# A change to a kernel

A Trainium2 kernel in raw Bass. Each change is traced through the code before it is run; then its result is given, and at the end why.

## The inputs

From the reference program:

~~~python
D_MODEL = 1024
BATCH = 1
SEQ = 256
DEPTH = 2
CTX_LEN = 256
GRID_W = 64
EPS = 1e-6
SSM_WIDTH = 512
SSM_GROUP = 16
SSM_GROUPS = SSM_WIDTH // SSM_GROUP
SSM_STATE = 64
DT_MIN = 0.001
DT_MAX = 0.1
RET_WIDTH = 512
RET_HEADS = 4
RET_HEAD_DIM = RET_WIDTH // RET_HEADS
RET_CHUNK = 128
ROPE_BASE = 10000.0
PEER_HEADS = 8
PEER_NKEYS = 128
PEER_EXPERTS = PEER_NKEYS * PEER_NKEYS
PEER_DKEY = 128
PEER_TOPK = 16
PEER_BLOCK = 128
IN_COLS = SSM_WIDTH + 4 * RET_WIDTH + 2 * D_MODEL
IN_SPLITS = (SSM_WIDTH, SSM_WIDTH + RET_WIDTH, SSM_WIDTH + 2 * RET_WIDTH,
             SSM_WIDTH + 3 * RET_WIDTH, SSM_WIDTH + 4 * RET_WIDTH,
             SSM_WIDTH + 4 * RET_WIDTH + D_MODEL)
kernel_name = "hybrid_s5_retention_peer_diffusion_trunk"
~~~

The reference program's inputs, by name, type and shape:

~~~text
x: float32 [1, 256, 1024]
c: float32 [1, 1024]
ctx: float32 [1, 256, 1024]
c_ctx: float32 [1024]
w_mod: float32 [2, 1024, 6144]
b_mod: float32 [2, 6144]
norm1_g: float32 [2, 1024]
norm2_g: float32 [2, 1024]
w_in: float32 [2, 1024, 4608]
ssm_B_re: float32 [2, 32, 64, 16]
ssm_B_im: float32 [2, 32, 64, 16]
ssm_C_re: float32 [2, 32, 16, 64]
ssm_C_im: float32 [2, 32, 16, 64]
ssm_D: float32 [2, 512]
ssm_lam_re_f: float32 [2, 32, 64]
ssm_lam_im_f: float32 [2, 32, 64]
ssm_log_dt_f: float32 [2, 32]
ssm_lam_re_b: float32 [2, 32, 64]
ssm_lam_im_b: float32 [2, 32, 64]
ssm_log_dt_b: float32 [2, 32]
w_ssm_glu: float32 [2, 512, 2048]
ret_decay_f: float32 [2, 4]
ret_decay_b: float32 [2, 4]
w_ret_up: float32 [2, 512, 1024]
w_out: float32 [2, 1024, 1024]
peer_w_q: float32 [2, 1024, 1024]
peer_sub_keys: float32 [2, 8, 2, 128, 64]
peer_u: float32 [2, 16384, 1024]
peer_v: float32 [2, 16384, 1024]
final_norm_g: float32 [1024]
~~~

## The kernel

This version passes the check below. Parts that the changes do not touch are left out, as marked.

~~~python
import math
from contextlib import ExitStack
import concourse.bass as bass
import numpy as np
from concourse import mybir
P = 128
DM = 1024
KD = DM // P
CTX, SEQ = 256, 256
TL = CTX + SEQ
DEPTH = 2
SSM = 512
# ... lines 13 to 15 left out
GRID_W = 64
EPS = 1e-6
NH, NK, TOPK = 8, 128, 16
CANDS = TOPK + (TOPK - 1) * TOPK // 2
HALF = 64
RING = 4
SLOT = 2048
MOD_UNITS = 24
FRONT_UNITS = 6
DIST_UNIT = 1
S5_ITER = 4
MERGE_UNITS, OUT_UNITS, WQ_UNITS = 8, 4, 4
# ... lines 28 to 36 left out
C_SEL = 658
C_POW, C_DIAG = 660, 677
C_PAIR = 693
C_N = 757
# ... lines 41 to 43 left out
N_BMOD, N_G, N_FG, N_LAM, N_DEC, N_D, N_C = 0, 96, 128, 136, 328, 344, 360
N_N = 376
# ... lines 46 to 54 left out
STAGES = [("mod", 0, 0)]
for _l in range(DEPTH):
    STAGES += [("norm1", _l, 0), ("front", _l, 0), ("s5", _l, 0), ("ret", _l, 0), ("merge", _l, 0)]
    for _h in ((1, 0) if _l < DEPTH - 1 else (1,)):
        STAGES += [("norm2", _l, _h), ("route", _l, _h)]
    STAGES += [("gates", _l, 0), ("experts", _l, 0)]
# ... lines 61 to 66 stand in the diff
    return NK if l < DEPTH - 1 else NK // 2
# ... lines 68 to 75 stand in the diff
        out[st] = base
        base += units_of(st)
# ... lines 78 to 80 left out
for _st in STAGES:
    X_COUNT[_st] = _n
    _n += OUT_UNITS if _st[0] == "merge" else _st[0] == "experts"
# ... lines 84 to 100 left out
        self.eng, self.sem, self.n, self.extra = eng, sem, 0, None
    def value(self):
        return self.n if self.extra is None else self.extra + self.n
    def link(self, ins):
        self.mark(ins)
        self.eng.wait_ge(self.sem, self.value())
# ... lines 107 to 114 left out
def build_program(nc, a, until=None):
    stages = STAGES if until is None else STAGES[:until]
    ctx = ExitStack()
    with ctx:
        def sb(name, shape, dt=F32, on=ctx):
            return on.enter_context(nc.sbuf_tensor(name, shape, dt))
        def sem(name):
            return ctx.enter_context(nc.semaphore(name))
# ... lines 123 to 128 left out
        ehi = sb("ehi", [P, 4, DM], F32R)
        cst = sb("cst", [P, C_N])
        par = sb("par", [P, N_N])
        s5p = sb("s5p", [P, 6, LANES])
        lg = sb("lg", [P, DEPTH * 2 * RH])
        modT = sb("modT", [P, DEPTH, 6, KD, 2])
        gain = sb("gain", [P, DEPTH, 2, KD, 2])
        lend = ExitStack()
        ring = sb("ring", [P, RING, SLOT], on=lend)
        lend.close()
        elo = sb("elo", [P, RING, SLOT], F32R)
# ... lines 140 to 145 stand in the diff
        kT = sb("kT", [P, RH, TL], on=mix)
# ... lines 147 to 154 stand in the diff
        sub = ExitStack()
        sq1 = sb("sq1", [P, KD, TL], on=sub)
        sb("rows_space", [P, 3 * DM], on=sub)
        rs1 = sb("rs1", [P, TL], on=sub)
        sub.close()
        sub = ExitStack()
        pw = sb("pw", [P, 2, NG, 17], on=sub)
        r8 = sb("r8", [P, NG], on=sub)
        scr = sb("scr", [P, 4, TL], on=sub)
        phase = sb("phase", [P, NG, 17], on=sub)
        tab = sb("tab", [P, 2, 8, NC], on=sub)
        qk = sb("qk", [P, 2, 8, P], on=sub)
        gk = sb("gk", [P, 2, 8, 9 * 16], on=sub)
# ... lines 168 to 173 stand in the diff
        unat = pj[:, 20:24, :].rearrange("p a b -> p (a b)").rearrange("p (g r c) -> p g r c", r=4, c=16)
        ynat = gst[:, 1, :, :].rearrange("p g c -> p (g c)").rearrange("p (t c) -> p t c", t=T8)
        pmag = tab[:, :, :, :].rearrange("p a g c -> p (a g c)")[:, 0:NG * 17].rearrange("p (a b) -> p a b", b=17)
        sub.close()
        sub = ExitStack()
        decay = sb("decay", [P, RH, 2, 512], on=sub)
        dtmp = sb("dtmp", [P, RH, 512], on=sub)
        sd = sb("sd", [P, 2, 6, 256], on=sub)
        oT = sb("oT", [P, RH, TL], on=sub)
        osq = sb("osq", [P, RH, TL], on=sub)
        sub.close()
        sub = ExitStack()
# ... lines 186 to 192 left out
        first = ExitStack()
# ... lines 194 to 196 left out
        first = ExitStack()
# ... lines 198 to 227 left out
        mrow1 = sb("mrow1", [P, 6 * DM], on=over)
# ... lines 229 to 246 left out
        cond1 = sb("cond1", [P, KD, 32], on=over)
# ... lines 248 to 254 left out
        over.close()
        peer.close()
        ps = ctx.enter_context(nc.psum_tensor("ps", [P, 8, 512], F32))
# ... lines 258 to 262 left out
        x_low_back, x_half_back, x_back = sem("x_low_back"), sem("x_half_back"), sem("x_back")
        stored = sem("stored")
# ... lines 265 to 270 stand in the diff
        k_ps, k_copied, kbar_ready, k_out, m_in = (
            sem("k_ps"), sem("k_copied"), sem("kbar_ready"), sem("k_out"), sem("m_in"))
# ... lines 273 to 308 left out
        def arrived(eng, u, i=None, per=0):
            n = 16 * (u // RING + 1)
            eng.wait_ge(unit_in[u % RING], n if i is None else i * (16 * per // RING) + n)
        def unit_used(eng, u, i=None, per=0):
            n = u // RING + 1
            eng.wait_ge(used[u % RING], n if i is None else i * (per // RING) + n)
        def slot(u, k, n):
            return ring[:, u % RING, 0:k * n].rearrange("p (k n) -> p k n", n=n)
        CREDIT = {s.name: n for s, n in ((mod_row, 4), (gate_ready, 4), (gate_ps, 4), (w_ready, 2))}
        def count(eng, s, n):
            eng.wait_ge(s, n + CREDIT[s.name])
# ... lines 320 to 330 left out
        def _(sp):
            sp.dma_start(cst[:, :], a["consts"]).then_inc(const_in, 16)
            sp.dma_start(par[:, :], a["params"]).then_inc(const_in, 16)
            sp.dma_start(xT[:, :, :], a["x_t"]).then_inc(const_in, 16)
            def load(u, src, i=None, per=0):
                n = u // RING
                if i is None:
                    if n >= 1:
                        sp.wait_ge(used[u % RING], n)
                else:
                    sp.wait_ge(used[u % RING], i * (per // RING) + n)
                w = src.shape[-1]
                sp.dma_start(ring[:, u % RING, 0:w], src).then_inc(unit_in[u % RING], 16)
            def stream(u, src, count):
                head = RING if u < RING else 0
                for k in range(head):
                    load(u + k, src[k])
                turns_ = (count - head) // RING
                with sp.Fori(0, turns_) as i:
                    for k in range(RING):
                        load(u + head + k, src[bass.ds(i * RING + (head + k), 1)].rearrange("o p n -> (o p) n"), i, RING)
            for st in stages:
# ... lines 353 to 362 stand in the diff
                    def taps(i):
                        n = 4 * l + i
# ... lines 365 to 368 left out
                        for b in range(T8):
                            src = scratch.rearrange("(j r) g x -> r g j x", j=4)[0:16, :, :, 16 * b:16 * b + P]
                            dst = mk[16 * b:16 * b + 16, :, :].rearrange("p (g j) x -> p g j x", g=2)
                            sp.dma_start(dst, src).then_inc(m_in, 16)
                    load(u, a["s5_bc"][l, 0])
# ... lines 374 to 377 left out
                    for i in range(1, S5_ITER):
# ... lines 379 to 381 left out
                        if i + 1 < S5_ITER:
                            load(u + 4 * i + 4, a["s5_bc"][l, i + 1])
                        load(u + 4 * i + 3, a["w_side"][l, 3 * i + 2])
                elif kind == "ret":
                    load(u, a["dist"])
                elif kind == "merge":
                    stream(u, a["w_merge"][l], MERGE_UNITS)
                    stream(u + MERGE_UNITS, a["w_out"][l], OUT_UNITS)
                elif kind == "route":
                    stream(u, a["w_q"][l], WQ_UNITS)
                    if h == 1:
# ... lines 393 to 400 stand in the diff
                        load(e + k, a["experts"][l, k])
                    with sp.Fori(0, dense_tokens(l) // 16) as i:
                        for b in range(2):
                            count(sp, gate_ready, i * 4 + (gb + 2 * b + 2))
                            sp.dma_start(a["gate_scratch"][bass.ds(i * 2 + b, 1)].rearrange("o p n t -> (o p) n t"),
                                         spill[:, b, :, :]).then_inc(spill_out[b], 16)
                elif kind == "experts" and l < DEPTH - 1:
                    back = a["gate_scratch"].rearrange("m p n t -> p m n t")
                    def turns(first, n):
# ... lines 410 to 428 left out
        def _(pool):
            for st in stages:
# ... lines 431 to 441 left out
                elif kind == "experts":
                    gn, first = gathers_before(l), NK - gathers(l)
                    pool.wait_ge(gidx_ready, l + 1)
                    if l == DEPTH - 1:
                        for t_ in (gidx, gval):
                            pool.dma_start(t_[0:HALF, first:NK], t_[HALF:P, 0:NK - first]).then_inc(shift_in, 16)
# ... lines 448 to 457 left out
                    pool.wait_ge(a_ready, units_before(st) + NK)
# ... lines 459 to 463 left out
        def _(pe):
            pe.wait_ge(const_in, 48)
            def mm(out, w, x, start, stop, **k):
                return pe.matmul(out, w, x, start=start, stop=stop, **k)
            def norm_mean(st, sqb, w):
                n = norms_before(st)
                for k in range(KD):
# ... lines 471 to 493 stand in the diff
                u = BASE[st]
# ... lines 495 to 502 stand in the diff
                    norm_mean(st, sq2, 256)
                elif kind == "final":
# ... lines 505 to 517 stand in the diff
                                        pe.wait_ge(h_ready, KD * norms_before(("norm1", l, 0)) + c + 1)
                                    rows = (hT[:, c, 3 - t:TL:4]
                                            if k < 2 else hT[:, c, t * P:(t + 1) * P])
                                    last = mm(ps[:, b + t // 2, (t % 2) * 256:(t % 2) * 256 + 256],
                                              rows, wide[:, c, :], c == 0, c == KD - 1)
                        else:
# ... lines 524 to 530 stand in the diff
                    pe.wait_ge(proj_out, 18 * l + FRONT_UNITS)
                    def chunks(i):
                        n = 4 * l + i
                        pe.wait_ge(ys_ready, max(n - 1, 0))
                        for g in range(8):
                            for h_ in range(2):
                                rows = unat[:, 8 * i + g, :, :].rearrange("p r c -> p (r c)")
                                last = mm(ps[HALF * (1 - h_):HALF * (1 - h_) + HALF, 7, NC * g:NC * g + NC], rows,
# ... lines 539 to 596 left out
                    def side(k, i):
                        v = u + 4 * i + 1 + k
                        arrived(pe, v)
                        pe.wait_ge(proj_out, 18 * l + FRONT_UNITS + 3 * i + max(k - 1, 0))
                        b = 2 * (k % 2)
                        w = slot(v, 2 * KD, P)
                        for j in range(2):
                            for c in range(KD):
                                last = mm(ps[:, b + j, 0:w_], w[:, j * KD + c, :], hT[:, c, lo:hi],
                                          c == 0, c == KD - 1)
                        last.then_inc(used[v % RING], 1)
# ... lines 608 to 613 stand in the diff
                        ahead = i + 1 < S5_ITER
                        drive(i)
# ... lines 616 to 630 left out
                elif kind == "ret":
# ... lines 632 to 667 left out
                    def means(half):
                        pe.wait_ge(osq_ready, 2 * l + half + 1)
# ... lines 670 to 675 left out
                elif kind == "merge":
# ... lines 677 to 680 left out
                    def products(j, parts):
                        w = slot(u + j, 12, P)
                        for part in parts:
                            src = gT if part == 2 else uT
# ... lines 685 to 687 left out
                        if 2 in parts:
                            last.then_inc(used[(u + j) % RING], 1)
# ... lines 690 to 700 left out
                    for j in range(OUT_UNITS):
# ... lines 702 to 710 left out
                        last.then_inc(used[v % RING], 1)
                elif kind == "route":
                    p = passes_before(st)
                    def queries(k):
                        arrived(pe, u + k)
                        if k >= 2:
                            pe.wait_ge(qr_ready, WQ_UNITS * p + k - 1)
# ... lines 718 to 724 left out
                        last.then_inc(used[(u + k) % RING], 1)
                    def scores(k):
                        pe.wait_ge(qr_ready, WQ_UNITS * p + k + 1)
                        if k >= 2:
                            pe.wait_ge(score_ready, WQ_UNITS * p + k - 1)
                        for tb in range(2):
                            for j in range(2):
                                last = mm(ps[:, 2 + 2 * (k % 2) + tb, j * 256:j * 256 + 256],
# ... lines 733 to 736 left out
                    for k in range(1, WQ_UNITS):
                        queries(k)
                        scores(k - 1)
                    scores(WQ_UNITS - 1)
                    pe.wait_ge(score_ready, WQ_UNITS * (p + 1))
# ... lines 742 to 748 stand in the diff
                        for k in range(3):
                            last = pe.transpose(ps[:, tb, k * P:(k + 1) * P], pick[:, tb, k, :], ident)
# ... lines 751 to 767 left out
                elif kind == "experts":
# ... lines 769 to 785 left out
                    def down(k, i):
# ... lines 787 to 801 left out
                        last.then_inc(used[v % RING], 1)
# ... lines 803 to 831 left out
        def _(act):
# ... lines 833 to 854 left out
            def mod_rows(u, row, first, n, bank):
                with act.Fori(0, n // RING) as i:
                    for k in range(RING):
                        unit_used(act, u + k, i, RING)
                        act.activation(row[:, bass.ds(i * (256 * RING) + 256 * (first + k), 256)],
                                       ps[:, bank + k, 0:256], ACT.Copy).then_inc(mod_row, 1)
            for st in stages:
                kind, l, h = st
                u = BASE[st]
                if kind == "mod":
                    own.link(act.activation(par[:, N_C:N_C + 16], par[:, N_C:N_C + 16], ACT.Silu))
                    filled(cond0, 1)
                    squares(("norm1", 0, 0), hT, 0, TL)
                    own.link(act.activation(lg[:, :], par[:, N_DEC:N_DEC + 16], ACT.Exp))
                    own.link(act.activation(lg[:, :], lg[:, :], ACT.Copy, scale=-1.0))
                    act.activation(sp_(S_DT), par[:, N_LAM + 128:N_LAM + 192], ACT.Exp).then_inc(s5_lam, 1)
                    act.wait_ge(s5_angle, 1)
                    act.activation(sp_(S_R), sp_(S_LR), ACT.Exp)
                    act.activation(sp_(S_SIN), sp_(S_T1), ACT.Sin)
# ... lines 874 to 880 stand in the diff
                        act.wait_ge(x_back, 16 * passes_done(st))
                        squares(st, sq1, 0, TL)
# ... lines 883 to 892 left out
                elif kind == "front":
                    act.wait_ge(pow_arg, l + 1)
                    own.link(act.activation(pw[:, 0, :, :], phase[:, :, :], ACT.Abs))
                    act.activation(pw[:, 0, :, :], pw[:, 0, :, :], ACT.Sin, scale=-TWO_PI_IN, bias=cst[:, C_HPI:C_HPI + 1])
                    act.activation(pw[:, 1, :, :], phase[:, :, :], ACT.Sin, scale=TWO_PI_IN)
# ... lines 898 to 904 stand in the diff
                            if k < 2:
                                dst = unat[:, 16 * k:16 * k + 16, :, :].rearrange("p g r c -> p r g c")
                                src = src.rearrange("p r (g c) -> p r g c", c=16)
                            else:
                                dst = vN[:, :, (k - 2) * 256:(k - 1) * 256]
# ... lines 910 to 915 stand in the diff
                    def tables(i):
# ... lines 917 to 921 left out
                        act.activation(cos, cos, ACT.Sin, scale=-TWO_PI_IN,
                                       bias=cst[:, C_HPI:C_HPI + 1])
                        act.activation(tab[:, 1, :, :].rearrange("p g (a b) -> p (g a) b", b=16), phase[:, :, 0:16], ACT.Sin, scale=TWO_PI_IN
                                       ).then_inc(table_ready, 1)
                    def weights_out(i, c):
                        n = 4 * l + i
                        act.wait_ge(w_ps, 2 * n + c + 1)
                        act.activation(wk[:, c, :, :].rearrange("p g x -> p (g x)"),
                                       ps[:, 4:6, :].rearrange("p b x -> p (b x)"), ACT.Copy).then_inc(w_copied, 1)
                    def taps_out(i):
# ... lines 932 to 934 left out
                        src = ps[:, 6, :].rearrange("p (g x) -> p g x", g=2)[:, :, 0:240]
                        act.activation(kbar[:, :, :], src, ACT.Copy).then_inc(k_copied, 1)
# ... lines 937 to 949 left out
                    def columns_out(i):
                        n = 4 * l + i
                        act.wait_ge(yt_ps, n + 1)
                        act.activation(uT[:, i, :].rearrange("p (c t) -> p c t", t=T8),
                                       ps[:, 7, :].rearrange("p (t c) -> p c t", t=T8), ACT.Copy).then_inc(ys_ready, 1)
                    def side_out(k, i):
                        unit_used(act, u + 4 * i + 1 + k)
                        b = 2 * (k % 2)
                        act.activation(pj[:, 6 * i + 2 * k:6 * i + 2 * k + 2, lo:hi], ps[:, b:b + 2, 0:w_],
                                       ACT.Copy).then_inc(proj_out, 1)
# ... lines 960 to 981 left out
                elif kind == "ret":
# ... lines 983 to 991 left out
                    def copied(hd):
                        act.wait_ge(o_ps, l * RH + hd + 1)
                        act.activation(oT[:, hd, lo:hi], ps[:, 6 + hd % 2, lo:hi], ACT.Copy).then_inc(o_copied, 1)
                    def squared(half):
                        act.wait_ge(o_copied, RH * l + 2 * half + 2)
                        s_ = slice(2 * half, 2 * half + 2)
                        act.activation(osq[:, s_, lo:hi], oT[:, s_, lo:hi], ACT.Square).then_inc(osq_ready, 1)
                    def deviation(half):
                        act.wait_ge(omean_ready, 2 * l + half + 1)
# ... lines 1001 to 1021 left out
                elif kind == "route":
                    p = passes_before(st)
                    def scores_out(k):
                        act.wait_ge(score_out, WQ_UNITS * p + k + 1)
                        b = 2 + 2 * (k % 2)
                        act.activation(sc[:, :, 4 * k:4 * k + 4, :].rearrange("p t a n -> p t (a n)"), ps[:, b:b + 2, :],
                                       ACT.Copy).then_inc(score_ready, 1)
                    if l == DEPTH - 1:
                        act.wait_ge(h_ready, KD * (norms_before(("norm2", l, h)) + 1))
                        act.activation(h2d[:, :, :].rearrange("p c (s t) -> p c s t", s=2),
                                       h2T[:, :, 192:256].unsqueeze(2).to_broadcast([P, KD, 2, 64]), ACT.Copy
                                       ).then_inc(h2d_ready, 1)
                    for k in range(WQ_UNITS):
                        unit_used(act, u + k)
                        act.activation(qrT[:, 2 * k:2 * k + 2, :],
                                       ps[:, k % 2, :].rearrange("p (a b) -> p a b", a=2), ACT.Copy).then_inc(qr_ready, 1)
                        if k:
                            scores_out(k - 1)
                    scores_out(WQ_UNITS - 1)
# ... lines 1041 to 1047 stand in the diff
                    idxT = peer_tiles(l)[1]
                    if l == DEPTH - 1:
                        act.activation(h2n[:, :], ps[:, 4:6, :].rearrange("p b d -> p (b d)"), ACT.Copy)
                        act.activation(idxT[:, :, 0:P], ps[:, 0, 0:3 * P].rearrange("p (k t) -> p k t", k=3), ACT.Copy)
                        act.activation(idxT[:, :, P:192], ps[:, 1, 0:3 * P].rearrange("p (k t) -> p k t", k=3)[:, :, 0:64],
                                       ACT.Copy).then_inc(pick_col, 1)
                    elif h:
                        act.activation(idxT[:, :, 0:256].rearrange("p k (b t) -> p b k t", b=2),
                                       ps[:, 0:2, 0:3 * P].rearrange("p b (k t) -> p b k t", k=3), ACT.Copy
# ... lines 1057 to 1061 left out
                elif kind == "gates":
                    gb, ng = groups_before(st), dense_tokens(l) // 4
                    _, idxT, gate, _, _, _ = peer_tiles(l)
                    def columns(n):
                        count(act, gate_ps, gb + n + 2)
                        b, m = 4 + n % 4, n // 2
                        src = ps[:, b:b + 2, :].rearrange("p b (t n) -> p n b t", n=NK)
                        if l:
                            dst = gate[:, :, 4 * n:4 * n + 8].rearrange("p n (b t) -> p n b t", b=2)
                            act.activation(dst, src, ACT.Copy).then_inc(gate_ready, 2)
# ... lines 1072 to 1088 left out
                elif kind == "experts":
                    ub = units_before(st)
                    actT = peer_tiles(l)[3]
                    def u_high(k, i):
# ... lines 1093 to 1095 left out
                        act.activation(ehi[:, k % 2, :], ring[:, (u + k) % RING, 0:DM], ACT.Copy).then_inc(uhi_ready, 1)
# ... lines 1097 to 1105 left out
                    def gathered(n, i):
                        act.wait_ge(dot_ready, i * turn + (gn + n + 1))
                        at, from_ = bass.ds(i * turn + n, 1), bass.ds(i * turn + (n + NK - gathers(l)), 1)
                        own.link(act.activation(ga[:, at], ga[:, at], ACT.Gelu))
                        act.activation(gw[:, at], ga[:, at], ACT.Copy, scale=gval[:, from_]).then_inc(gw_ready, 1)
# ... lines 1111 to 1131 left out
                    for tb in range((dense_tokens(l) + P - 1) // P):
                        act.activation(yout[:, tb, :], ps[:, 2 * tb:2 * tb + 2, :], ACT.Copy).then_inc(y_copied, 1)
        @block.vector
        def _(dve):
# ... lines 1136 to 1144 left out
            def normed(st, rs, w, dst, lo, gains, done):
                if st != ("norm1", 0, 0):
                    inverted(st, rs, w)
                for k in range(KD):
                    for hf in range(w // 256):
                        side = hf if w > 256 else lo // CTX
                        s_ = slice(hf * 256, hf * 256 + 256)
# ... lines 1152 to 1169 stand in the diff
                kind, l, h = st
                u = BASE[st]
                if kind == "mod":
                    v.memset(cond0[:, :, :], 0.0).then_inc(cond_zero, 1)
                    v.memset(zeros[:, :], 0.0)
                    lr, li = par[:, N_LAM:N_LAM + 64], par[:, N_LAM + 64:N_LAM + 128]
# ... lines 1176 to 1195 left out
                    link(v.tensor_scalar(sp_(S_COS), sp_(S_COS), -1.0, None, ALU.add))
                    link(v.tensor_tensor(sp_(S_T0), lr, lr, ALU.mult))
                    link(v.tensor_tensor(sp_(S_T1), li, li, ALU.mult))
                    link(v.tensor_tensor(sp_(S_T0), sp_(S_T0), sp_(S_T1), ALU.add))
# ... lines 1200 to 1202 left out
                    link(v.tensor_tensor(sp_(S_T0), sp_(S_T0), sp_(S_T1), ALU.add))
                    link(v.tensor_tensor(sp_(S_BR), sp_(S_T0), sp_(S_T2), ALU.mult))
                    link(v.tensor_tensor(sp_(S_T0), sp_(S_SIN), lr, ALU.mult))
                    link(v.tensor_tensor(sp_(S_T1), sp_(S_COS), li, ALU.mult))
# ... lines 1207 to 1213 stand in the diff
                    normed(st, rs2, 256, h2T, CTX * h, lambda k, s: gain[:, l, 1, k, s:s + 1], h_scaled)
                    dve.wait_ge(h_ready, KD * (norms_before(st) + 1))
# ... lines 1216 to 1219 left out
                elif kind == "final":
                    normed(st, rs2, 256, fout, CTX, lambda k, s: par[:, N_FG + k:N_FG + k + 1], fin_ready)
                elif kind == "front":
                    lanes = slice(l * NG, (l + 1) * NG)
                    kk = cst[:, C_POW:C_POW + 17].unsqueeze(1).to_broadcast([P, NG, 17])
                    wide = lambda k: s5p[:, k, lanes].unsqueeze(2).to_broadcast([P, NG, 17])
# ... lines 1226 to 1246 left out
                elif kind == "s5":
# ... lines 1248 to 1266 left out
                    def kernel_in(i):
# ... lines 1268 to 1280 left out
                        v.tensor_tensor(q1, q1, x1, ALU.add).then_inc(q_ready, 1)
# ... lines 1282 to 1304 left out
                    def skip(i):
                        n = 4 * l + i
                        dve.wait_ge(k_copied, n + 1)
                        for g2 in range(2):
# ... lines 1309 to 1311 left out
                            last.then_inc((used[(u + 4 * i) % RING], kbar_ready)[g2], 1)
# ... lines 1313 to 1358 left out
                elif kind == "ret":
# ... lines 1360 to 1373 left out
                    v.tensor_tensor(decay[:, :, 1, :], decay[:, :, 1, :], dtmp[:, :, :], ALU.add).then_inc(used[u % RING], 1)
                    for j, src in enumerate((qT, kT)):
# ... lines 1376 to 1381 left out
                        v.tensor_tensor(src[:, :, CTX:TL], src[:, :, CTX:TL], oT[:, :, 0:256], ALU.add).then_inc(roped, 1)
                        dve.wait_ge(roped, 2 * l + j + 1)
                    scale = P ** -0.5
                    for hd in range(RH):
                        b = 3 * (hd % 2)
                        dve.wait_ge(score_ps, l * RH + hd + 1)
                        if hd == 0:
                            unit_used(dve, u)
                        if hd >= 2:
                            dve.wait_ge(o_ps, l * RH + hd - 1)
                        for g, (bank, which) in enumerate(((0, 1), (1, 0), (2, 0))[:3 if lo == 0 else 2]):
                            last = v.scalar_tensor_tensor(
                                sd[:, hd % 2, 2 * g:2 * g + 2, :].rearrange("p a t -> p (a t)"), ps[:, b + bank, :],
                                scale, decay[:, hd, which, :], ALU.mult, ALU.mult)
                        last.then_inc(sd_ready, 1)
                    for half in range(2):
                        s_ = slice(2 * half, 2 * half + 2)
                        dve.wait_ge(ostd_ready, 2 * l + half + 1)
# ... lines 1400 to 1405 stand in the diff
                    lo, hi = layer_width(l)
                    w_ = hi - lo
                    for j in range(MERGE_UNITS):
                        dve.wait_ge(sg_ready, KD * l + j + 1)
                        unit_used(dve, u + j)
# ... lines 1411 to 1413 left out
                        v.tensor_tensor(mT[:, j, 0:w_], mt1[:, j % 2, 0:w_], mt2[:, j % 2, 0:w_], ALU.add).then_inc(m_ready, 1)
                    for j in range(OUT_UNITS):
                        unit_used(dve, u + MERGE_UNITS + j)
# ... lines 1417 to 1424 left out
                elif kind == "route":
                    p = passes_before(st)
                    if next_mod(st) is not None:
                        v.memset(cond1[:, :, :], 0.0).then_inc(cond_zero, 1)
                    streams = [(tb, s_) for tb in range(2) for s_ in range(2)]
                    for hd in range(NH + 1):
                        key, sums = hd < NH, hd > 0
                        if key and hd % 2 == 0:
                            dve.wait_ge(score_ready, WQ_UNITS * p + hd // 2 + 1)
# ... lines 1434 to 1488 left out
                    link(v.tensor_reduce(ssum[:, :], b3, AX_X, ALU.add))
                    link(v.reciprocal(ssum[:, :], ssum[:, :]))
                    for tb in range(2):
                        last = v.tensor_tensor(pick[:, tb, 2, :].rearrange("p (k h) -> p h k", h=NH), best[:, tb, :, :],
                                               ssum[:, NH * tb:NH * tb + NH].unsqueeze(2).to_broadcast([P, NH, TOPK]),
                                               ALU.mult)
                    last.then_inc(pick_ready, 1)
                    if not h or l == DEPTH - 1:
                        dve.wait_ge(pick_ready, p + 1)
                        v.tensor_copy(gval[:, :], pick[:, 1, 2, :])
                        link(v.scalar_tensor_tensor(place[:, 0:P], pick[:, 1, 0, :], float(NK), pick[:, 1, 1, :],
# ... lines 1500 to 1507 stand in the diff
                    dve.wait_ge(pick_col, routes_by(l))
                    dve.wait_ge(x_held, 16 * (l + 1))
                    for n in range(dense_tokens(l) // 4):
                        g, k = n % 4, 4 * n + 3
                        count(dve, gate_ps, gb + n - 3)
                        v.tensor_tensor(hot[:, g, 1, 0:3, :], iota.unsqueeze(1).to_broadcast([P, 3, P]),
                                        idxT[:, 1, 4 * n:4 * n + 3].unsqueeze(2).to_broadcast([P, 3, P]), ALU.is_equal
# ... lines 1515 to 1520 left out
                elif kind == "experts":
# ... lines 1522 to 1532 left out
                    def dot(n, i):
                        gather_arrived(dve, l, n, i)
                        at = bass.ds(i * per + n, 1)
# ... lines 1536 to 1538 left out
                    def add_row(n, i):
# ... lines 1540 to 1542 left out
                        at = bass.ds(i * per + n, 1)
# ... lines 1544 to 1604 left out
def constants():
# ... lines 1606 to 1631 left out
    for d in range(P):
        at = (t // GRID_W if d < 64 else t % GRID_W).astype(np.float32) * freqs[d % 32]
# ... lines 1634 to 1647 left out
    out["w_mod"] = tiles(f("w_mod"), 1, 256).reshape(L, MOD_UNITS, P, 2048)
    w_in = f("w_in")
    u, q, k, v, g, gs, gr = np.split(w_in, [512, 1024, 1536, 2048, 2560, 3584], axis=2)
    out["w_front"] = np.concatenate([tiles(np.concatenate([u, v], 2), 1, 256).reshape(L, 4, P, 2048),
                                     tiles(k, 2).reshape(L, 2, P, 2048)], 1)
# ... lines 1653 to 1709 left out
~~~

## The check

Each version is built for the chip and then run in the instruction-level simulator with its race detector on. The run must end, and the outputs must be finite and agree with the reference within bounds. A version can fail by a data race, a semaphore race, a deadlock, NaN or inf, wrong values, a read of memory that it has not written, or a refusal by the build. The simulator fills memory that was never written with NaN and refuses most reads of bytes that still belong to an earlier tile. The race detector takes semaphore waits and drains, with what follows from them, as order. Queue order serves between TensorE's matmuls and transposes, except in the row-tile case below; on another engine it does not order a compute instruction's write after an earlier compute instruction's read, whatever the distance. It also counts as data races, when nothing orders them, two engines on one PSUM bank and 32-partition quadrant, reads included; two matmuls from different row tiles of one tiling mode into one bank and quadrant; and two Pool instructions in which different Q7 cores both read or both write the same 16 partitions, the cores being counted from each operand's start partition. A wait on an engine's compute instruction covers its earlier compute instructions. Most reads of SBUF or PSUM bytes last written under another tensor's name are refused, padding included.

## Change 1, to the kernel above

~~~diff
--- before.py
+++ after.py
@@ -61,6 +61,14 @@
 STAGES += [("final", 0, 1)]
 def next_mod(stage):
     return {("route", 0, 1): 0, ("route", 0, 0): 1}.get(stage)
+EARLY, LATE = 2 * MOD_UNITS // 6, 3 * MOD_UNITS // 6
+LAST = MOD_UNITS - EARLY - LATE
+def front_at(l, k):
+    return 3 * k if l == 0 else k
+def late_at(m):
+    return 3 * (m // 2) + 1 + m % 2
+def last_mod(stage):
+    return LAST if stage == ("route", 0, 1) else 0
 def dense_tokens(l):
     return 384 if l < DEPTH - 1 else 192
 def gathers(l):
@@ -68,8 +76,8 @@
 def gathers_before(l):
     return sum(gathers(m) for m in range(l))
 def units_of(stage):
-    return {"mod": MOD_UNITS, "front": FRONT_UNITS, "s5": 4 * S5_ITER, "ret": DIST_UNIT,
-            "merge": MERGE_UNITS + OUT_UNITS, "route": WQ_UNITS + MOD_UNITS // 2 * (next_mod(stage) is not None), "experts": NK}.get(stage[0], 0)
+    return {"mod": EARLY, "front": FRONT_UNITS + LATE * (stage[1] == 0), "s5": 4 * S5_ITER, "ret": DIST_UNIT,
+            "merge": MERGE_UNITS + OUT_UNITS, "route": WQ_UNITS + last_mod(stage) + MOD_UNITS // 2 * (next_mod(stage) is not None), "experts": NK}.get(stage[0], 0)
 def first_units():
     base, out = 0, {}
     for st in STAGES:
@@ -140,6 +148,8 @@
         zeros = sb("zeros", [P, P])
         mix = ExitStack()
         mcst = sb("mcst", [P, M_N], on=mix)
+        cond0 = sb("cond0", [P, KD, 32], on=mix)
+        mcol = sb("mcol", [P, 48], on=mix)
         hT = sb("hT", [P, KD, TL], on=mix)
         uT = sb("uT", [P, CT, TL], on=mix)
         vN = sb("vN", [P, TL // P, SSM], on=mix)
@@ -147,8 +157,7 @@
         pj = sb("pj", [P, 24, TL], on=mix)
         qT, gT, gsT, grT = pj[:, 0:4, :], pj[:, 4:8, :], pj[:, 8:16, :], pj[:, 16:24, :]
         sub = ExitStack()
-        mrow0 = sb("mrow0", [P, 6 * DM], on=sub)
-        cond0 = sb("cond0", [P, KD, 32], on=sub)
+        mrow0 = sb("mrow0", [P, 2 * DM], on=sub)
         s5w = sb("s5w", [P, 9, LANES], on=sub)
         s5k = sb("s5k", [P, LANES], I32, on=sub)
         sub.close()
@@ -168,6 +177,9 @@
         wk = sb("wk", [P, 2, 8, P], on=sub)
         kbar = sb("kbar", [P, 2, 240], on=sub)
         mk = sb("mk", [P, 8, P], on=sub)
+        late = ExitStack()
+        mrowL = sb("mrowL", [P, 3 * DM], on=late)
+        late.close()
         u2 = sb("u2", [P, 2, 8, NC], on=sub)
         gst = sb("gst", [P, 2, 8, NC], on=sub)
         hx = sb("hx", [P, 2, 8, NC], on=sub)
@@ -265,6 +277,7 @@
         used = [sem(f"used{s}") for s in range(RING)]
         dve_own, act_own = sem("dve_own"), sem("act_own")
         cond_zero, cond_ready, mod_row, mod_col, mod_done = sem("cond_zero"), sem("cond_ready"), sem("mod_row"), sem("mod_col"), sem("mod_done")
+        mod_out = sem("mod_out")
         s5_lam, s5_angle, s5_trig = sem("s5_lam"), sem("s5_angle"), sem("s5_trig")
         pow_arg, pow_trig = sem("pow_arg"), sem("pow_trig")
         q_ready, g_ready, w_ps, w_copied = sem("q_ready"), sem("g_ready"), sem("w_ps"), sem("w_copied")
@@ -353,10 +366,13 @@
                 kind, l, h = st
                 u = BASE[st]
                 if kind == "mod":
-                    stream(u, a["w_mod"][0], MOD_UNITS)
+                    stream(u, a["w_mod"][0, 0:EARLY], EARLY)
                 elif kind == "front":
                     for k in range(FRONT_UNITS):
-                        load(u + k, a["w_front"][l, k])
+                        load(u + front_at(l, k), a["w_front"][l, k])
+                        if l == 0:
+                            for m in (2 * k, 2 * k + 1):
+                                load(u + late_at(m), a["w_mod"][0, EARLY + m])
                     sp.wait_ge(h_ready, KD * (norms_before(("norm1", l, 0)) + 1))
                     sp.dma_start(mcst[:, :], a["mixer_consts"]).then_inc(mcst_in, 16)
                 elif kind == "s5":
@@ -393,8 +409,10 @@
                         sp.wait_ge(h_ready, KD * (norms_before(("norm2", l, h)) + 1))
                         sp.dma_start(keys[:, :, :], a["keys"][l]).then_inc(keys_in, 16)
                     half = next_mod(st)
+                    if last_mod(st):
+                        stream(u + WQ_UNITS, a["w_mod"][0, EARLY + LATE:MOD_UNITS], LAST)
                     if half is not None:
-                        stream(u + WQ_UNITS, a["w_mod"][l + 1, MOD_UNITS // 2 * half:MOD_UNITS // 2 * (half + 1)], MOD_UNITS // 2)
+                        stream(u + WQ_UNITS + last_mod(st), a["w_mod"][l + 1, MOD_UNITS // 2 * half:MOD_UNITS // 2 * (half + 1)], MOD_UNITS // 2)
                 elif kind == "gates" and l < DEPTH - 1:
                     gb, e = groups_before(st), BASE[("experts", l, 0)]
                     for k in range(RING):
@@ -471,23 +489,24 @@
                     pe.wait_ge(sq_ready, KD * n + k + 1)
                     last = mm(ps[:, 7, 0:w], cst[:, C_ONES_D:C_ONES_D + P], sqb[:, k, :], k == 0, k == KD - 1)
                 last.then_inc(mean_ready, 1)
+            def mod_row_of(v, n, bank, cond, i=0):
+                arrived(pe, v, i, RING)
+                count(pe, mod_row, i * RING + (n - 3))
+                w = slot(v, KD, 256)
+                for half in range(2):
+                    for j in range(4):
+                        c = 2 * j + half
+                        last = mm(ps[32 * j:32 * j + 32, bank, 0:256], cond[:, c, :], w[:, c, :], half == 0, half == 1)
+                last.then_inc(used[v % RING], 1)
             def mod_rows(u, l, first, n, bank, cond):
                 with pe.Fori(0, n // RING) as i:
                     for k in range(RING):
-                        v = u + k
-                        arrived(pe, v, i, RING)
-                        count(pe, mod_row, i * RING + (l * MOD_UNITS + first + k - 3))
-                        w = slot(v, KD, 256)
-                        for half in range(2):
-                            for j in range(4):
-                                c = 2 * j + half
-                                last = mm(ps[32 * j:32 * j + 32, bank + k, 0:256], cond[:, c, :], w[:, c, :],
-                                          half == 0, half == 1)
-                        last.then_inc(used[v % RING], 1)
-            def mod_columns(l, s0, s1, row, bank):
+                        mod_row_of(u + k, l * MOD_UNITS + first + k, bank + k, cond, i)
+            def mod_columns(l, s0, s1, row, bank, begin=0):
                 count(pe, mod_row, l * MOD_UNITS + MOD_UNITS // 6 * s1)
                 for c in range(s0 * KD, s1 * KD):
-                    last = mm(ps[:, bank, 2 * c:2 * c + 2], row[:, c * P:(c + 1) * P], cst[:, C_SEL:C_SEL + 2], True, True)
+                    at = (c - begin * KD) * P
+                    last = mm(ps[:, bank, 2 * c:2 * c + 2], row[:, at:at + P], cst[:, C_SEL:C_SEL + 2], True, True)
                 last.then_inc(mod_col, 1)
             for st in stages:
                 kind, l, h = st
@@ -495,8 +514,8 @@
                 if kind == "mod":
                     norm_mean(("norm1", 0, 0), hT, TL)
                     pe.wait_ge(cond_ready, 1)
-                    mod_rows(u, 0, 0, MOD_UNITS, 0, cond0)
-                    mod_columns(0, 0, 6, mrow0, 4)
+                    mod_rows(u, 0, 0, EARLY, 0, cond0)
+                    mod_columns(0, 0, 2, mrow0, 4)
                 elif kind == "norm1" and l:
                     norm_mean(st, sq1, TL)
                 elif kind == "norm2":
@@ -505,13 +524,14 @@
                     norm_mean(st, sq2, 256)
                 elif kind == "front":
                     for k in range(FRONT_UNITS):
-                        arrived(pe, u + k)
+                        f = u + front_at(l, k)
+                        arrived(pe, f)
                         if k >= 2:
                             pe.wait_ge(proj_out, 18 * l + k - 1)
                         b = 2 * (k % 2)
-                        w = slot(u + k, 2 * KD, P)
+                        w = slot(f, 2 * KD, P)
                         if k < 4:
-                            wide = slot(u + k, KD, 256)
+                            wide = slot(f, KD, 256)
                             for t in range(TL // P):
                                 for c in range(KD):
                                     if k + t == 0:
@@ -524,7 +544,12 @@
                             for j in range(2):
                                 for c in range(KD):
                                     last = mm(ps[:, b + j, :], w[:, j * KD + c, :], hT[:, c, :], c == 0, c == KD - 1)
-                        last.then_inc(used[(u + k) % RING], 1)
+                        last.then_inc(used[f % RING], 1)
+                        if l == 0:
+                            for m in (2 * k, 2 * k + 1):
+                                mod_row_of(u + late_at(m), EARLY + m, 4 + m % 4, cond0)
+                    if l == 0:
+                        mod_columns(0, 2, 5, mrowL, 6, 2)
                 elif kind == "s5":
                     lo, hi = layer_width(l)
                     w_ = hi - lo
@@ -608,6 +633,7 @@
                     chunks(0)
                     arrived(pe, u)
                     weights(0, 0)
+                    pe.wait_ge(mod_out, 1)
                     taps(0)
                     weights(0, 1)
                     for i in range(S5_ITER):
@@ -742,7 +768,10 @@
                     half = next_mod(st)
                     if half is not None:
                         pe.wait_ge(cond_ready, 2 + half)
-                        mod_rows(u + WQ_UNITS, l + 1, MOD_UNITS // 2 * half, MOD_UNITS // 2, 4, cond1)
+                        if last_mod(st):
+                            mod_rows(u + WQ_UNITS, 0, EARLY + LATE, LAST, 4, cond1)
+                            mod_columns(0, 5, 6, mrow1, 3)
+                        mod_rows(u + WQ_UNITS + last_mod(st), l + 1, MOD_UNITS // 2 * half, MOD_UNITS // 2, 4, cond1)
                         mod_columns(l + 1, 3 * half, 3 * half + 3, mrow1, 2)
                     pe.wait_ge(pick_ready, p + 1)
                     for tb in range(2 if h else 1):
@@ -874,7 +903,7 @@
                     act.activation(sp_(S_COS), sp_(S_T2), ACT.Sin, scale=-1.0,
                                    bias=cst[:, C_HPI:C_HPI + 1]).then_inc(s5_trig, 1)
                     stddev(("norm1", 0, 0), rs1, TL)
-                    mod_rows(u, mrow0, 0, MOD_UNITS, 0)
+                    mod_rows(u, mrow0, 0, EARLY, 0)
                 elif kind == "norm1":
                     if l:
                         act.wait_ge(x_ready, X_COUNT[st])
@@ -898,7 +927,7 @@
                     act.activation(pmag, pmag, ACT.Exp)
                     act.activation(r8[:, :], s5p[:, S_LR, l * NG:(l + 1) * NG], ACT.Exp, scale=8.0).then_inc(pow_trig, 1)
                     for k in range(FRONT_UNITS):
-                        unit_used(act, u + k)
+                        unit_used(act, u + front_at(l, k))
                         b = 2 * (k % 2)
                         if k < 4:
                             src = ps[:, b:b + 2, :].rearrange("p b (t c) -> p (b t) c", c=256)
@@ -910,6 +939,14 @@
                         else:
                             dst, src = kT[:, 2 * k - 8:2 * k - 6, :], ps[:, b:b + 2, :]
                         act.activation(dst, src, ACT.Copy).then_inc(proj_out, 1)
+                        if l == 0:
+                            for m in (2 * k, 2 * k + 1):
+                                unit_used(act, u + late_at(m))
+                                act.activation(mrowL[:, 256 * m:256 * m + 256], ps[:, 4 + m % 4, 0:256], ACT.Copy
+                                               ).then_inc(mod_row, 1)
+                    if l == 0:
+                        act.wait_ge(mod_col, 2)
+                        act.activation(mcol[:, :], ps[:, 6, 2 * 2 * KD:2 * 5 * KD], ACT.Copy).then_inc(mod_out, 1)
                 elif kind == "s5":
                     lo, hi = layer_width(l)
                     w_ = hi - lo
@@ -1041,7 +1078,9 @@
                     half = next_mod(st)
                     if half is not None:
                         filled(cond1, 2 + half)
-                        mod_rows(u + WQ_UNITS, mrow1, MOD_UNITS // 2 * half, MOD_UNITS // 2, 4)
+                        if last_mod(st):
+                            mod_rows(u + WQ_UNITS, mrow1, EARLY + LATE, LAST, 4)
+                        mod_rows(u + WQ_UNITS + last_mod(st), mrow1, MOD_UNITS // 2 * half, MOD_UNITS // 2, 4)
                     act.wait_ge(exp_in, p + 1)
                     act.activation(best[:, :, :, :], best[:, :, :, :], ACT.Exp).then_inc(exp_out, 1)
                     act.wait_ge(pick_ps, p + 1)
@@ -1152,18 +1191,17 @@
                         last = v.scalar_tensor_tensor(dst[:, k, s_], xT[:, k, lo + hf * 256:lo + hf * 256 + 256],
                                                       gains(k, side), rs[:, s_], ALU.mult, ALU.mult)
                     last.then_inc(done, 1)
-            def mod_tables(l, s0, s1, bank):
-                n_done = 1 if l == 0 else 2 * l + s0 // 3
+            def mod_tables(l, s0, s1, src, n_done):
                 dve.wait_ge(mod_col, n_done)
                 b = par[:, N_BMOD + 48 * l + KD * s0:N_BMOD + 48 * l + KD * s1].unsqueeze(2).to_broadcast([P, KD * (s1 - s0), 2])
-                link(v.tensor_tensor(modT[:, l, s0:s1, :, :].rearrange("p s k c -> p (s k) c"),
-                                     ps[:, bank, 2 * KD * s0:2 * KD * s1].rearrange("p (a c) -> p a c", c=2), b, ALU.add))
-                for n in range(s0 // 3, s1 // 3):
-                    g = par[:, N_G + 16 * l + 8 * n:N_G + 16 * l + 8 * n + 8].unsqueeze(2).to_broadcast([P, 8, 2])
-                    link(v.tensor_scalar(gain[:, l, n, :, :], modT[:, l, 3 * n + 1, :, :], 1.0, None, ALU.add))
-                    last = v.tensor_tensor(gain[:, l, n, :, :], gain[:, l, n, :, :], g, ALU.mult)
-                    if 3 * n + 3 < s1:
+                last = v.tensor_tensor(modT[:, l, s0:s1, :, :].rearrange("p s k c -> p (s k) c"),
+                                       src.rearrange("p (a c) -> p a c", c=2), b, ALU.add)
+                for n in range(2):
+                    if s0 <= 3 * n + 1 < s1:
                         link(last)
+                        g = par[:, N_G + 16 * l + 8 * n:N_G + 16 * l + 8 * n + 8].unsqueeze(2).to_broadcast([P, 8, 2])
+                        link(v.tensor_scalar(gain[:, l, n, :, :], modT[:, l, 3 * n + 1, :, :], 1.0, None, ALU.add))
+                        last = v.tensor_tensor(gain[:, l, n, :, :], gain[:, l, n, :, :], g, ALU.mult)
                 last.then_inc(mod_done, 1)
                 dve.wait_ge(mod_done, n_done)
             for st in stages:
@@ -1207,7 +1245,7 @@
                     link(v.tensor_tensor(sp_(S_T0), sp_(S_T0), sp_(S_T1), ALU.subtract))
                     link(v.tensor_tensor(sp_(S_BI), sp_(S_T0), sp_(S_T2), ALU.mult))
                     inverted(("norm1", 0, 0), rs1, TL)
-                    mod_tables(0, 0, 6, 4)
+                    mod_tables(0, 0, 2, ps[:, 4, 0:4 * KD], 1)
                 elif kind == "norm1":
                     normed(st, rs1, TL, hT, 0, lambda k, s: gain[:, l, 0, k, s:s + 1], h_scaled)
                 elif kind == "norm2":
@@ -1400,6 +1438,9 @@
                         dve.wait_ge(o_copied, RH * l + 2 * half + 2)
                         link(v.reciprocal(osq[:, s_, lo:hi], osq[:, s_, lo:hi]))
                         link(v.tensor_tensor(oT[:, s_, lo:hi], oT[:, s_, lo:hi], osq[:, s_, lo:hi], ALU.mult))
+                    if l == 0:
+                        dve.wait_ge(mod_out, 1)
+                        mod_tables(0, 2, 5, mcol[:, :], 2)
                     dve.wait_ge(gates_on, 2 * l + 2)
                     v.tensor_tensor(gT[:, :, lo:hi], oT[:, :, lo:hi], gT[:, :, lo:hi], ALU.mult).then_inc(yr_ready, 1)
                 elif kind == "merge":
@@ -1500,8 +1541,10 @@
                                                     ALU.mult, ALU.add))
                         v.tensor_copy(gidx[:, :], place[:, 0:P]).then_inc(gidx_ready, 1)
                     half = next_mod(st)
+                    if last_mod(st):
+                        mod_tables(0, 5, 6, ps[:, 3, 10 * KD:12 * KD], 3)
                     if half is not None:
-                        mod_tables(l + 1, 3 * half, 3 * half + 3, 2)
+                        mod_tables(l + 1, 3 * half, 3 * half + 3, ps[:, 2, 6 * half * KD:6 * (half + 1) * KD], 4 + half)
                 elif kind == "gates":
                     gb = groups_before(st)
                     idxT = peer_tiles(l)[1]
~~~

### Trace

1. Hunks in order.
 - Constants: EARLY = 8, LATE = 12, LAST = 4; `front_at`, `late_at`, `last_mod`, `units_of` change ring numbering.
 - SBUF: `cond0` and a new `mcol` enter `mix`; `mrow0` shrinks to 2*DM; a new `mrowL` shares bytes with `u2`, `gst`, `hx`.
 - Semaphore `mod_out` is new.
 - SP: mod streams 8 units, front interleaves 12, route (0,1) adds 4.
 - PE: `mod_row_of`, `mod_columns(begin)`, banks 4 to 7 in front, bank 3 in route, a `mod_out` wait before `taps(0)`.
 - ACT: `mrowL` evacuation, `mcol` copy, extra route rows.
 - DVE: `mod_tables` takes `src` and `n_done`; calls in mod, ret and route.

2. Ring numbering. Mod holds units 0..7. Front at l = 0 starts at 8 with 18 units. `front_at` gives 0,3,6,9,12,15; `late_at` gives 1,2,4,5,...,16,17. Each of 0..17 is named once, and SP loads in that order. S5 starts at 26, formerly 30; both are 2 mod 4. Route (0,1) has 4+4+12 units, so everything after it has its old base. Each unit gives one `used` increment. For unit 12, `load` waits `used[0] >= 3`, met by units 0, 4, 8. The numbering closes.

3. Does `i=0` upset the helper waits? `arrived(pe, v, i, RING)` gives 0 + 16*(v//4+1). `count` waits for `n-3` plus credit 4; the setup line for the credit is left out, but the formula is the former one. For n = 8 that asks for 5 evacuations, and mod made 8. For n = 12 (m = 4, bank 4 again) it asks for 9, so m = 0 is out of bank 4. For n = 19 (bank 7) it asks for 16, so m = 7 is out. In mod's loop, i = 1, k = 3 has 4+(3-3) = 4, so row 3 is out of bank 3. Bank reuse is guarded.

4. Can front's banks meet earlier readers? Front products use banks 0..3; `mod_columns(0, 0, 2, mrow0, 4)` waited for 8 rows, so ACT has left them. Bank 4 is read by DVE in `mod_tables(0, 0, 2, ...)`, before `normed` leads to `h_ready`; PE waits `h_ready` at k + t == 0, ahead of the first late row. Bank 7's mean is read before the same point. Late rows are full-K matmuls differing only in column tile, so no row-tile clash arises.

5. Front by hand on three queues. PE: k = 0, m = 0, m = 1, k = 1 and so on; ACT evacuates in that order. At k = 2 PE needs `proj_out >= 1`, at k = 5 `>= 4`; ACT supplies each before the later late rows. ACT first waits `pow_arg`, from DVE, which does not need these late rows. There is no cycle.

6. Front's columns: PE waits for 20 rows, then c = 16..39 with `at` = 0..23*128, inside 3072. `mrowL` receives 256*m up to 2816..3071, full. Output is bank 6 columns 32..79, 48 floats; ACT reads `2*2*KD:2*5*KD` = 32:80 after `mod_col >= 2`. `mcol` is 48 wide. Later `chunks(0)` writes bank 7, `weights` banks 4 and 5, all evacuated at 20 rows. `taps(0)` goes to bank 6, which ACT may still be reading; `pe.wait_ge(mod_out, 1)` stands right before it and closes that collision.

7. Do `mrowL` bytes meet live tensors? With NG 32 and NC 64, its sub offset is 4352+128+8192+2176+4096+8192+9216+8192+1920+4096 = 50560, ending at 62848. `u2`, `gst`, `hx` take exactly those 12288 bytes. `rs1` sits at 28672..30720, clear. ACT work on u2 or gst in s5 stands after its `mod_col >= 2` wait. DVE work fed by `chunks` follows a PE instruction later than `mod_columns`. Whether DVE writes one of the three without a wait lies in omitted lines; nothing printed shows it.

8. The shrunken `mrow0` puts `s5w` at 8192..10496 and `s5k` behind it, now under `scr` (4480..12672). DVE chains those parameter operations with `link`, and ACT's reads end before `s5_trig`. `pw` covers `mrow0`'s first bytes; ACT writes it after `pow_arg`, behind DVE's `mod_col` wait, so PE's reads are over. `cond0` in `mix` survives front, where PE still reads it. It is zeroed and filled under that name. Mix grows by 1216 bytes; the total cannot be formed, and relations between shifted mix tensors and peer tensors are partly in omitted lines.

9. `mod_tables` indices. Call (0,2): n = 0, since 0 <= 1 < 2. Call (2,5): n = 1, since 2 <= 4 < 5. Call (5,6): no gain. Layer 1 halves (0,3) and (3,6): n = 0 and n = 1. Bias is KD*(s1-s0) columns: 16, 24, 8; sources are 32, 48, 16 floats. `link(last)` comes before modT is reread, and the final `last` gets `mod_done` only. Counts `n_done` 1, 2, 3, 4, 5 match the PE order of `mod_col` and the DVE order: mod, ret, route (0,1) twice, route (0,0).

10. Is every modulation row ready before use? Entry 1's gain is made in mod; entries 2..4 in ret, before merge and norm2; entry 5 in route (0,1), before experts. The ret call waits `mod_out >= 1` for `mcol`, a value set in front, so it cannot stall.

11. Route (0,1). PE has waited `score_ready` for all four groups, so banks 2..5 are evacuated. Rows n = 20..23 go to banks 4..7, asking for 17..20 evacuations. ACT writes `mrow1` 5120..6143; PE reads c = 40..47, the same columns, after 24 rows. Output is bank 3 columns 80..95, and DVE reads `10 * KD:12 * KD`. The next rows (n = 24, bank 4) ask for 21. Layer-1 columns go to bank 2, picks to banks 0 and 1. Could later scores overwrite bank 3 early? Route (0,0) scores need queries of h2T, which DVE produces after `mod_tables`.

12. `mrow1`'s top is overwritten by half 1 in route (0,0); ACT waits `unit_used` on PE matmuls issued after the bank-3 columns, and the Trainium skill's TensorE page has matmuls complete in program order. That closes.

13. Forecast: no printed line gives a fault. The riskiest new access is the `mcol` read of bank 6 beside `taps(0)`, closed by `pe.wait_ge(mod_out, 1)`. The residue is layout overlap in `mix`, `over` and the `u2` region, which would most likely show as a data race. A pass is expected.

Verdict before the run: it passes the check (chance of passing: 77 in 100).

### Result

The version passed the check. It also gave the right result on a Trainium2 chip.

## Why change 1 passed

A near version failed with a data race:

~~~text
PsumBankConflict: PSUM bank conflict (core 0): DVE READ(ps) and the earlier PE WRITE(ps) both use PSUM bank 2, partitions 0-31, and nothing orders them: the earlier instruction is PE instruction #1636 and engine DVE is only synchronized with PE instructions through #1612.
Prior Instruction I-3551 :  PE Matmult out=[dt.float32@ps_set+1070:[[4096, 128], [1, 2]]] in=[dt.float32@cst_set+658:[[757, 128], [1, 2]], dt.float32@mrow1_set+2944:[[6144, 128], [1, 128]]] start_tensor_calc=True stop_tensor_calc=True tile_size=(128, 128) tile_position=(0, 0)  update:S[mod_col]++1
[cut]
~~~

From that version to this one:

~~~diff
--- before.py
+++ after.py
@@ -771,5 +771,5 @@
                         if last_mod(st):
                             mod_rows(u + WQ_UNITS, 0, EARLY + LATE, LAST, 4, cond1)
-                            mod_columns(0, 5, 6, mrow1, 2)
+                            mod_columns(0, 5, 6, mrow1, 3)
                         mod_rows(u + WQ_UNITS + last_mod(st), l + 1, MOD_UNITS // 2 * half, MOD_UNITS // 2, 4, cond1)
                         mod_columns(l + 1, 3 * half, 3 * half + 3, mrow1, 2)
@@ -1543,5 +1543,5 @@
                     half = next_mod(st)
                     if last_mod(st):
-                        mod_tables(0, 5, 6, ps[:, 2, 10 * KD:12 * KD], 3)
+                        mod_tables(0, 5, 6, ps[:, 3, 10 * KD:12 * KD], 3)
                     if half is not None:
                         mod_tables(l + 1, 3 * half, 3 * half + 3, ps[:, 2, 6 * half * KD:6 * (half + 1) * KD], 4 + half)
~~~

In stage `("route", 0, 1)` PE makes two column sets: `mod_columns(0, 5, 6, mrow1, 3)`, then, after twelve more row units, `mod_columns(l + 1, 3 * half, 3 * half + 3, mrow1, 2)`. DVE's first `mod_tables` waits only for `mod_col` 3, so PE may already be writing the second set while DVE reads the first. PE has no wait on that read.

The near version put both in bank 2. Its message names a PE write at `ps_set+1070`: 1070 - 1024 = 46, so bank 2, c = 23, with `mrow1_set+2944` = 23 * 128. That is the last of the 24 layer 1 column matmuls. The message as printed does not give the DVE read's columns. The layer 1 `mod_tables` waits for `mod_col` 4, which that very matmul raises, so the unordered read is the other one that the repair moves, `ps[:, 2, 10 * KD:12 * KD]`, columns 80 to 95. Synchronization through #1612 and a write at #1636 leave 24 instructions, the size of that set. DVE is thus ordered behind the row units as well, likely through ACT's `exp_out`, but not behind the layer 1 columns.

Disjoint columns do not help: the message and the Trainium skill's PSUM page both count bank and quadrant, reads included. Bank 3 in both calls separates the accesses. Its earlier scores are out after `pe.wait_ge(score_ready, WQ_UNITS * (p + 1))`; the later rows use banks 4 to 7 and this route's picks banks 0 and 1. The layer 1 read of bank 2 waits for `mod_col` 4.

The trace in hindsight. Step 11 comes nearest: it places the row 5 columns in bank 3 and the layer 1 columns in bank 2, and asks when bank 3 is next written. It does not say that PE can write the layer 1 columns while DVE still reads the first set, which is the risk the near version met. Steps 12 and 13 go to the reuse of `mrow1` and to bank 6, both properly closed. Steps 7 and 8 left DVE writes to `u2`, `gst` and `hx`, and the overlaps of shifted `mix` tensors, to left-out lines; the pass settles them for the checker. Step 11's claim that route (0,0) scores follow `mod_tables` also leans on a left-out PE wait.

To carry over. When a change adds a second PSUM result that another engine reads late, check which bank TensorE writes next without waiting for that read, and compare by bank and quadrant, not by columns.
